# A change to a kernel

A Trainium2 kernel in Tile for eight cores. Each change is traced through the code before it is run; then its result is given, and at the end why.

## The inputs

From the reference program:

~~~python
D_MODEL = 1024
BATCH = 1
SEQ = 2048
DEPTH = 1
D_MIX = D_MODEL
D_CONV = D_MIX // 2
CONV_GROUPS = 8
CONV_WIDTH = 3
D_DELTA = D_MIX - D_CONV
DN_HEADS = 4
DN_HEAD_DIM = D_DELTA // DN_HEADS
DN_CONV_WIDTH = 4
DN_CHUNK = 64
N_GROUPS = 4
EXPERTS_PER_GROUP = 8
N_EXPERTS = N_GROUPS * EXPERTS_PER_GROUP
TOP_K = 2
D_EXPERT = D_MODEL // 4
MOE_BLOCK = 128
LN_EPS = 1e-5
RMS_EPS = 1e-6
DEEP_ALPHA = (2 * DEPTH) ** 0.25
DEEP_BETA = (8 * DEPTH) ** -0.25
IN_SPLITS = [D_CONV, D_CONV, D_CONV, 3 * D_DELTA, D_DELTA, DN_HEADS, DN_HEADS]
D_IN = sum(IN_SPLITS)
kernel_name = "hymba_conv_gdn_hiermoe_deepnorm_adaln"
_drawn_inputs = setup_float32
def setup_float32(seed: int = 0) -> dict:
    key = jax.random.key(0)
    ks = jax.random.split(key, 24)
    f32 = jnp.float32
    nrm = lambda k, shape, s: jax.random.normal(k, shape, f32) * s
    dt = jnp.exp(jax.random.uniform(ks[10], (DEPTH, DN_HEADS), f32, math.log(1e-3), math.log(1e-1)))
    return {
        "x": nrm(ks[0], (BATCH, SEQ, D_MODEL), 1.0),
        "c": nrm(ks[1], (BATCH, D_MODEL), 1.0),
        "w_ada": nrm(ks[2], (DEPTH, D_MODEL, 6 * D_MODEL), D_MODEL ** -0.5),
        "b_ada": nrm(ks[3], (DEPTH, 6 * D_MODEL), 0.01),
        "w_in": nrm(ks[4], (DEPTH, D_MODEL, D_IN), D_MODEL ** -0.5),
        "conv_w": nrm(ks[5], (DEPTH, CONV_WIDTH, D_CONV), CONV_WIDTH ** -0.5),
        "conv_norm_w": 1.0 + nrm(ks[6], (DEPTH, D_CONV), 0.01),
        "dn_conv_w": nrm(ks[7], (DEPTH, DN_CONV_WIDTH, 3 * D_DELTA), DN_CONV_WIDTH ** -0.5),
        "dn_A_log": jnp.log(jax.random.uniform(ks[8], (DEPTH, DN_HEADS), f32, 1.0, 16.0)),
        "dn_dt_bias": dt + jnp.log(-jnp.expm1(-dt)),
        "dn_norm_w": 1.0 + nrm(ks[9], (DEPTH, DN_HEAD_DIM), 0.01),
        "w_out": nrm(ks[11], (DEPTH, D_MIX, D_MODEL), D_MIX ** -0.5 * DEEP_BETA),
        "ln1_g": 1.0 + nrm(ks[12], (DEPTH, D_MODEL), 0.01),
        "ln1_b": nrm(ks[13], (DEPTH, D_MODEL), 0.01),
        "w_grp": nrm(ks[14], (DEPTH, D_MODEL, N_GROUPS), D_MODEL ** -0.5),
        "b_grp": nrm(ks[15], (DEPTH, N_GROUPS), 0.01),
        "w_exp": nrm(ks[16], (DEPTH, D_MODEL, N_EXPERTS), D_MODEL ** -0.5),
        "b_exp": nrm(ks[17], (DEPTH, N_EXPERTS), 0.01),
        "w_gate": nrm(ks[18], (DEPTH, N_EXPERTS, D_MODEL, D_EXPERT), D_MODEL ** -0.5),
        "w_up": nrm(ks[19], (DEPTH, N_EXPERTS, D_MODEL, D_EXPERT), D_MODEL ** -0.5),
        "w_down": nrm(ks[20], (DEPTH, N_EXPERTS, D_EXPERT, D_MODEL), D_EXPERT ** -0.5 * DEEP_BETA),
        "ln2_g": 1.0 + nrm(ks[21], (DEPTH, D_MODEL), 0.01),
        "ln2_b": nrm(ks[22], (DEPTH, D_MODEL), 0.01),
    }
def setup_float32(seed=0):
    import zlib
    import numpy as np
    out = dict(_drawn_inputs(seed))
    spreads = {}
    factors = {'b_ada': 3.171,
     'conv_norm_w': 8.0,
     'dn_norm_w': 8.0,
     'ln1_g': 3.837,
     'ln1_b': 3.66,
     'b_grp': 33.462,
     'b_exp': 8.0,
     'ln2_g': 30.684,
     'ln2_b': 31.103}
    for name, (base, spread) in spreads.items():
        noise = np.random.default_rng([zlib.crc32(name.encode()), seed]).standard_normal(out[name].shape)
        drawn = base * np.exp(spread * noise) if base else spread * noise
        out[name] = __import__('jax').numpy.asarray(drawn.astype(out[name].dtype))
    for name, factor in factors.items():
        out[name] = (out[name] * factor).astype(out[name].dtype)
    return out
def setup_inputs():
    return {k: jnp.asarray(v).astype(jnp.bfloat16) for k, v in setup_float32(0).items()}
~~~

## The kernel

This version passes the check below. Parts that the changes do not touch are left out, as marked.

~~~python
# ... lines 1 to 18 stand in the diff
    t = [(i == j), (i <= j)]
# ... lines 20 to 26 left out
def kernel(tc, ins, outs):
# ... lines 28 to 30 left out
    c16 = nc.inline_tensor(tab.astype(np.float16), name="c16tab")
    c32 = nc.inline_tensor(np.ascontiguousarray(tab[:, :256]), name="c32tab")
    hmask = nc.inline_tensor(np.repeat((np.arange(8) > 0).astype(np.float32)[:, None], 128, 1), name="hmasktab")
    V, S, G, T = nc.vector, nc.scalar, nc.gpsimd, nc.tensor
    def mm(o, l, r, start=True, stop=True):
        return T.matmul(o, l, r, start=start, stop=stop)
# ... lines 37 to 50 stand in the diff
        per = top.enter_context(tc.sbuf_pool(name="persist", bufs=1))
        psp = top.enter_context(tc.psum_pool(name="ps", bufs=8))
        def ps(dt=F32, n=512):
# ... lines 54 to 64 stand in the diff
        blk64 = K16[:, 9 * 128:1280]
        ident32, triu32 = K32[:, 0:128], K32[:, 128:256]
        identb = per.tile([128, 128], BF, name="identb")
        ones32 = per.tile([128, 128], F32, name="ones32")
        onesb = per.tile([128, 128], BF, name="onesb")
        modT = per.tile([128, 8, 6], F32, name="modT")
# ... lines 71 to 95 stand in the diff
                ap = ins[nm][0]
                ap = ap.rearrange("t (m p) -> (t m) p", p=128) if len(ap.shape) == 2 else ap.rearrange("(m p) -> m p", p=128)
                prow_at[nm] = rows
                S.dma_start(out=prow[rows:rows + r, :], in_=ap)
# ... lines 100 to 115 stand in the diff
            cs = p1.tile([8, 128], F32, name="cs")
            S.activation(cs[:], crow[:], ACT.Exp, scale=-1.0)
# ... lines 118 to 120 left out
            V.tensor_tensor(cs3[:], crow[:], cs[:], ALU.mult)
            pc = ps()
            cT = p1.tile([128, 8], F16, name="cT")
# ... lines 124 to 146 stand in the diff
            for k in range(8):
                T.transpose(pxh[:, 4 * k:4 * k + 3], xh[:, k * 128:(k + 1) * 128], identb[0:3, 0:3])
# ... lines 149 to 160 left out
            for k in range(8):
                src = px[k // 4][:, (k % 4) * 256:(k % 4) * 256 + 256]
                if k % 3 == 2:
                    S.activation(hT[:, k, 4:260], src, ACT.Identity, bias=modT48[:, k:k + 1], scale=s1p[:, k:k + 1])
# ... lines 165 to 176 stand in the diff
                return p1.tile([128, 2, 4], dt, name=name)
            aexp = p1.tile([128, 4], F32, name="aexp")
            sa, sb_, sg, beta, gc, ge, egc, eend, ekend, scv, scw = [sc(n) for n in ("sa", "sb_", "sg", "beta", "gc", "ge", "egc", "eend", "ekend", "scv", "scw")]
# ... lines 180 to 192 left out
            pg = ps()
# ... lines 194 to 197 left out
            V.tensor_copy(gcf, pg[:, 0:8])
            V.tensor_copy(gef, pg[:, 8:16])
            S.activation(egc[:], gc[:], ACT.Exp)
# ... lines 201 to 215 stand in the diff
                        mm(pr[:, (h2 * 2 + c) * 128:(h2 * 2 + c + 1) * 128], sg[:, c, h:h + 1].to_broadcast([128, 128]), triu32)
# ... lines 217 to 223 left out
                sl = slice(hp * 2, hp * 2 + 2)
# ... lines 225 to 228 left out
            def conv_silu(col0, dw0, dst, hp):
                raw = wk.tile([128, 2, 260], F16, name="raw", bufs=3)
                for i in range(2):
# ... lines 232 to 234 left out
                    S.copy(raw[:, i, 1:260], p[:, 0:259])
                pcv = ps()
                for i in range(2):
# ... lines 238 to 248 stand in the diff
                V.tensor_tensor(sq[:], f, f, ALU.mult)
# ... lines 250 to 257 stand in the diff
            for hp in range(2):
                conv_silu(1536, 0, qT, hp)
            for hp in range(2):
                conv_silu(2560, 8, vT, hp)
            for hp in range(2):
# ... lines 263 to 269 stand in the diff
                    h, c = hp * 2 + i // 2, i % 2
                    kk_ = kT[:, h, c * 128:c * 128 + 128]
                    mm(p[:, i * 128:i * 128 + 128], kk_, kk_)
# ... lines 273 to 278 stand in the diff
                return t[:, hp * 2:hp * 2 + 2].rearrange("p h c t -> p (h c) t")
            Tc = [None, None]
            Uc = [None, None]
            for lv in range(7):
                for hp in range(2):
# ... lines 284 to 296 left out
                    else:
# ... lines 298 to 306 left out
                        if lv < 6:
                            pt = ps()
                            for i in range(4):
                                o = pt[:, i * 128:i * 128 + 128]
                                mm(o, Z[:, i], Tc[hp][:, i], True, False)
# ... lines 312 to 318 stand in the diff
                for i in range(4):
                    h, c = hp * 2 + i // 2, i % 2
                    T.transpose(pv[:, i * 128:i * 128 + 128], vT[:, h, c * 128:c * 128 + 128], ident)
                    T.transpose(pv[:, 512 + i * 128:640 + i * 128], kT[:, h, c * 128:c * 128 + 128], ident)
# ... lines 323 to 333 stand in the diff
                    for i in range(2):
                        mm(p[:, i * 256:i * 256 + 256], Uc[hp][:, q * 2 + i], vkb[:, hp * 4 + q * 2 + i, :])
                    (S.copy if q else V.tensor_copy)(uw[:, hp * 4 + q * 2:hp * 4 + q * 2 + 2].rearrange("p a b -> p (a b)"), p[:])
# ... lines 337 to 346 left out
            for hp in range(2):
# ... lines 348 to 353 left out
                for i in range(4):
                    h, c = hp * 2 + i // 2, i % 2
                    u = hp * 4 + i
                    V.scalar_tensor_tensor(AT[:, u], ident, eend[:, c, h:h + 1], pa[:, i * 128:i * 128 + 128], ALU.mult, ALU.subtract)
                    b = pb[i // 2]
                    o = (i % 2) * 256
# ... lines 360 to 378 stand in the diff
            for hp in range(2):
# ... lines 380 to 383 left out
                V.tensor_tensor(GT[:, hp * 4:hp * 4 + 4].rearrange("p a b -> p (a b)"), qd[:, hp * 2:hp * 2 + 2].rearrange("p h t -> p (h t)"), p[:], ALU.subtract)
            zz = p1.tile([128, 4, 256], F16, name="zz", tag="dec16")
            for hp in range(2):
# ... lines 387 to 394 stand in the diff
                    m = mp * 2 + i
# ... lines 396 to 413 left out
                blkb = p1.tile([128, 128], BF, name="blkb")
                if mp == 0:
                    V.tensor_copy(blkb[:], blk64)
# ... lines 417 to 447 stand in the diff
                po = ps()
                for i in range(4):
# ... lines 450 to 453 left out
                    mm(o, Sin[:, c, h, :], GT[:, u, :], False, True)
                sq = wk.tile([128, 512], BF, name="sq")
                S.activation(sq[:], po[:], ACT.Square)
# ... lines 457 to 526 stand in the diff
        msk = p1.tile([128, 2, 32], F16, name="msk")
        for c in range(2):
# ... lines 529 to 547 stand in the diff
                T.transpose(pt[:, k * 128:k * 128 + 128], n16[:, c, k * 128:k * 128 + 128], ident)
# ... lines 549 to 590 left out
        OHa = p1.tile([128, 4, 16, CAP], F16, name="OHa", tag="OH")
# ... lines 592 to 598 stand in the diff
        lft = p1.tile([128, 2, 32], F32, name="lft")
        ovc = p1.tile([128, 1], F32, name="ovc")
        V.tensor_scalar(lft[:], pos[:], float(CAP), None, ALU.is_gt)
# ... lines 602 to 607 left out
        for j in range(4):
# ... lines 609 to 619 left out
            with tc.collective(replica_groups=G8, shared_outs=[rx[j]], sems=1) as cc:
                i0 = cc.remote_dma_broadcast_einops(rx[j], sx[:], remote_sem=cc.sems[0], rearrange="R p S k a -> S p R k a")
                cc.wait_inc(cc.sems[0], i0, acquire=[rx[j]])
# ... lines 623 to 632 left out
        for c in range(2):
            V.tensor_tensor(acc[:, c], n16[:, c], ag, ALU.mult)
            V.tensor_tensor(acc[:, c], acc[:, c], ab, ALU.add)
        for j in range(4):
            hid = wk.tile([128, 2, IT, 8, 16], F16, name="hid")
# ... lines 638 to 655 stand in the diff
                cc.wait_inc(cc.sems[0], i0, acquire=[yr[j]])
        nov = nc.values_load(ovi[0:1, 0:1], min_val=0, max_val=128)
        with tc.If(nov > 0):
# ... lines 659 to 661 left out
            with tc.For_i(0, 32, 1) as e:
                we = p1.tile([128, 6144], BF, name="we", tag="rx")
                for w, nm in enumerate(("w_gate", "w_up", "w_down")):
                    kk = 2 if w == 2 else 8
# ... lines 666 to 668 left out
                hid = wk.tile([128, 2, 256], F16, name="hidf")
                for f in range(2):
                    pg, pu = ps(), ps()
                    for q, p in ((0, pg), (1, pu)):
                        for k in range(8):
# ... lines 674 to 680 stand in the diff
                        p = ps()
                        for f in range(2):
                            o = 4096 + f * 1024 + hf * 512
                            mm(p[:], hid[:, f, c * 128:c * 128 + 128], we[:, o:o + 512], f == 0, f == 1)
                        tf = wk.tile([128, 512], F32, name="tf", bufs=1)
                        sl = slice(hf * 512, hf * 512 + 512)
# ... lines 687 to 693 stand in the diff
            for hf in range(2):
                sl = slice(hf * 512, hf * 512 + 512)
# ... lines 696 to 702 left out
            mv = wk.tile([128, 2], F32, name="mv")
            V.bn_aggr(mv[:], st[:].rearrange("p a b -> p (a b)"))
            rstd = wk.tile([128, 1], F32, name="rstd")
            rsqrt(rstd[:], mv[:, 1:2], epst[:, 1:2], rstd[:])
# ... lines 707 to 713 stand in the diff
~~~

## The check

Each version is built for the chip and then run in the instruction-level simulator with its race detector on. The run must end, and the outputs must be finite and agree with the reference within bounds. A version can fail by a data race, a semaphore race, a deadlock, NaN or inf, wrong values, a read of memory that it has not written, or a refusal by the build. The simulator fills memory that was never written with NaN and refuses most reads of bytes that still belong to an earlier tile. Tile gives a tile its slot at its first write; tiles of one tag take their slots in the order in which the code first writes them, while other ready work may be reordered; a deadlock over slots is found when the kernel is built.

## Change 1, to the kernel above

~~~diff
--- before.py
+++ after.py
@@ -1,18 +1,15 @@
 import numpy as np
 from concourse import mybir
 import concourse.bass as bass
+from concourse.libnrt import CoreAddress, get_dma_mask_from_physical, logical_to_physical_core_id
 F32, F16, BF = mybir.dt.float32, mybir.dt.float16, mybir.dt.bfloat16
 ALU, ACT = mybir.AluOpType, mybir.ActivationFunctionType
-AXES = ("core_a", "core_b", "hbm")
 G8 = [list(range(8))]
 CAP = 48
 ALPHA = 2.0 ** 0.25
 LN_EPS, RMS_EPS = 1e-5, 1e-6
 def input_shard_spec():
-    return {
-        "w_ada": (None, None, AXES),
-        "b_ada": (None, AXES),
-    }
+    return {}
 def const_tables():
     i = np.arange(128)[:, None]
     j = np.arange(128)[None, :]
@@ -37,14 +34,11 @@
     def rsqrt(o, i, eps, tmp, scale=1.0):
         S.activation(tmp, i, ACT.Ln, bias=eps, scale=scale)
         S.activation(o, tmp, ACT.Exp, scale=-0.5)
-    def silu_e(o, p, th):
+    def silu(o, p, th):
         S.activation(th, p, ACT.Exp, scale=-1.0)
-        V.tensor_scalar(th, th, 1.0, 0.5, ALU.add, ALU.mult)
+        V.tensor_scalar_add(th, th, 1.0)
         V.reciprocal(th, th)
         V.tensor_tensor(o, th, p, ALU.mult)
-    def silu(o, p, th):
-        S.activation(th, p, ACT.Tanh, scale=0.5)
-        V.scalar_tensor_tensor(o, th, 1.0, p, ALU.add, ALU.mult)
     from contextlib import ExitStack
     top = ExitStack()
     with top:
@@ -54,11 +48,10 @@
             return psp.tile([128, n], dt, name="ps", tag="ps")
         S.preload_act_table_set("natural_log_exp_and_others")
         epst = per.tile([128, 3], F32, name="epst")
-        V.memset(epst[:, 2:3], 4 * RMS_EPS)
+        V.memset(epst[:, 2:3], LN_EPS / ALPHA ** 2)
         V.memset(epst[:, 0:1], RMS_EPS)
         V.memset(epst[:, 1:2], LN_EPS)
         pid = nc.sync.partition_id()
-        pid_v = nc.vector.partition_id()
         K16 = per.tile([128, 11 * 128 + CAP], F16, name="K16")
         K32 = per.tile([128, 256], F32, name="K32")
         ident, triu = K16[:, 0:128], K16[:, 128:256]
@@ -71,25 +64,30 @@
         modT48 = modT[:].rearrange("p r i -> p (r i)")
         prm = per.tile([128, 128], F32, name="prm")
         xt = per.tile([128, 2, 1024], BF, name="xt")
-        w_out = per.tile([128, 8, 1024], BF, name="w_out", tag="w_out")
+        wo16 = per.tile([128, 8, 1024], F16, name="wo16", tag="wo16")
+        wt = [per.tile([128, 6144], BF, name=f"wt{g}", tag=f"wt{g}") for g in range(4)]
         wr = per.tile([128, 8, 36], BF, name="wr")
         yT = per.tile([128, 8, 256], F16, name="yT")
         with tc.sbuf_pool(name="ph1", bufs=1) as p1, tc.sbuf_pool(name="wk", bufs=2) as wk:
             prow = p1.tile([128, 128], BF, name="prow")
             crow = p1.tile([8, 128], BF, name="crow")
-            brow = p1.tile([6, 128], BF, name="brow")
-            wada = p1.tile([128, 8, 768], BF, name="wada", tag="big16")
-            xh = p1.tile([3, 1024], BF, name="xh", tag="ex")
-            win = p1.tile([128, 8, 3592], BF, name="win")
+            browA = p1.tile([2, 128], BF, name="browA")
+            browB = p1.tile([4, 128], BF, name="browB")
+            wadaA = p1.tile([128, 8, 256], BF, name="wadaA", tag="hT")
+            wadaB = p1.tile([128, 8, 512], BF, name="wadaB", tag="vkuw")
+            xh = p1.tile([3, 1024], BF, name="xh", tag="Lm")
+            wz = p1.tile([128, 8, 520], BF, name="wz")
             alog = p1.tile([128, 2, 4], BF, name="alog")
             hm = p1.tile([128, 1], F32, name="hm")
-            S.dma_start(out=crow[:], in_=ins["c"][0].rearrange("(k p) -> k p", p=128))
-            S.dma_start(out=K16[:], in_=c16[:, :])
-            S.dma_start(out=brow[:], in_=ins["b_ada"][0].rearrange("(k p) -> k p", p=128))
+            nc.sync.dma_start(out=crow[:], in_=ins["c"][0].rearrange("(k p) -> k p", p=128))
             wav = ins["w_ada"][0].rearrange("(k p) n -> p k n", p=128)
-            for h in range(2):
-                nc.sync.dma_start(out=wada[:, 4 * h:4 * h + 4, :], in_=wav[:, 4 * h:4 * h + 4, :])
-            S.dma_start(out=K32[:], in_=c32[:, :])
+            nc.sync.dma_start(out=wadaA[:], in_=wav[:, :, bass.ds(pid * 256, 256)])
+            nc.sync.dma_start(out=browA[:], in_=ins["b_ada"][0, bass.ds(pid * 256, 256)].rearrange("(k p) -> k p", p=128))
+            S.dma_start(out=K16[:, 0:256], in_=c16[:, 0:256])
+            for c in range(2):
+                nc.sync.dma_start(out=xt[:, c, :], in_=ins["x"][0, bass.ds(pid * 256 + c * 128, 128), :])
+            nc.sync.dma_start(out=xh[:], in_=ins["x"][0, bass.ds((pid * 256 + 2045) % 2048, 3), :])
+            nc.sync.dma_start(out=hm[:], in_=hmask[bass.ds(pid, 1), :].rearrange("o p -> p o"))
             rows = 0
             prow_at = {}
             for nm, r in (("conv_w", 12), ("dn_conv_w", 48), ("conv_norm_w", 4), ("dn_norm_w", 1), ("ln1_g", 8), ("ln1_b", 8), ("ln2_g", 8), ("ln2_b", 8)):
@@ -100,16 +98,17 @@
                 rows += r
             for i, nm in enumerate(("dn_A_log", "dn_dt_bias")):
                 S.dma_start(out=alog[:, i, :], in_=ins[nm][0:1, :].to_broadcast([128, 4]))
-            for c in range(2):
-                nc.sync.dma_start(out=xt[:, c, :], in_=ins["x"][0, bass.ds(pid * 256 + c * 128, 128), :])
-            nc.sync.dma_start(out=xh[:], in_=ins["x"][0, bass.ds((pid * 256 + 2045) % 2048, 3), :])
-            nc.sync.dma_start(out=hm[:], in_=hmask[bass.ds(pid, 1), :].rearrange("o p -> p o"))
             wiv = ins["w_in"][0].rearrange("(k p) n -> p k n", p=128)
-            for a, b in ((3072, 3592), (1536, 2048), (2048, 2560), (2560, 3072), (512, 1024), (1024, 1536), (0, 512)):
-                nc.sync.dma_start(out=win[:, :, a:b], in_=wiv[:, :, a:b])
-            nc.sync.dma_start(out=w_out[:], in_=ins["w_out"][0].rearrange("(k p) n -> p k n", p=128))
-            nc.sync.dma_start(out=wr[:, :, 0:4], in_=ins["w_grp"][0].rearrange("(k p) n -> p k n", p=128))
-            nc.sync.dma_start(out=wr[:, :, 4:36], in_=ins["w_exp"][0].rearrange("(k p) n -> p k n", p=128))
+            def wcol(col):
+                if col >= 3072:
+                    return wz, col - 3072
+                g = (2, 3, 0, 1)[col // 768]
+                return wt[g][:].rearrange("p (k n) -> p k n", k=8), col % 768
+            def load_win(a, b):
+                t, o = wcol(a)
+                nc.sync.dma_start(out=t[:, :, o:o + b - a], in_=wiv[:, :, a:b])
+            load_win(2048, 2304)
+            load_win(2304, 2560)
             V.memset(ones32[:], 1.0)
             V.memset(onesb[:], 1.0)
             V.tensor_copy(identb[:], ident)
@@ -124,23 +123,45 @@
             mm(pc[:, 0:8], cs3[:], ident[0:8, 0:8])
             V.tensor_copy(cT[:], pc[:, 0:8])
             pm = ps()
-            mm(pm[:, 0:6], brow[:], identb[0:6, 0:6], True, False)
+            mm(pm[:, 0:2], browA[:], identb[0:2, 0:2], True, False)
             for kk in range(8):
-                for i in range(6):
-                    mm(pm[:, i:i + 1], wada[:, kk, i * 128:(i + 1) * 128], cT[:, kk:kk + 1], False, kk == 7 and i == 5)
+                for i in range(2):
+                    mm(pm[:, i:i + 1], wadaA[:, kk, i * 128:(i + 1) * 128], cT[:, kk:kk + 1], False, kk == 7 and i == 1)
             mymod = p1.tile([128, 6], F32, name="mymod")
-            V.tensor_copy(mymod[:], pm[:, 0:6])
-            with tc.collective(replica_groups=G8, shared_outs=[modT[:]], sems=1) as cc:
-                inc = cc.remote_dma_broadcast_einops(modT[:], mymod[:], remote_sem=cc.sems[0], repeat="R p f -> S p R f")
-                cc.wait_inc(cc.sems[0], inc, acquire=[modT[:]])
+            modA = per.tile([128, 8, 2], F32, name="modA")
+            modB = per.tile([128, 8, 4], F32, name="modB")
+            V.tensor_copy(mymod[:, 0:2], pm[:, 0:2])
+            with tc.collective(replica_groups=G8, shared_outs=[modA[:]], sems=1) as cc:
+                inc = cc.remote_dma_broadcast_einops(modA[:], mymod[:, 0:2], remote_sem=cc.sems[0], repeat="R p f -> S p R f")
+                cc.wait_inc(cc.sems[0], inc, acquire=[modA[:]])
+            mA = modA[:].rearrange("p r i -> p (r i)")
+            mB = modB[:].rearrange("p r i -> p (r i)")
+            V.tensor_copy(modT48[:, 0:16], mA)
+            V.tensor_copy(wz[0:1, 0, 0:1], mA[0:1, 0:1])
+            nc.sync.dma_start(out=wz[:], in_=wiv[:, :, 3072:3592])
+            load_win(1536, 2048)
+            load_win(2560, 3072)
+            S.dma_start(out=K16[:, 256:], in_=c16[:, 256:])
+            S.dma_start(out=K32[:], in_=c32[:, :])
+            nc.sync.dma_start(out=wadaB[:], in_=wav[:, :, bass.ds(2048 + pid * 512, 512)])
+            nc.sync.dma_start(out=browB[:], in_=ins["b_ada"][0, bass.ds(2048 + pid * 512, 512)].rearrange("(k p) -> k p", p=128))
+            load_win(512, 768)
+            load_win(768, 1024)
+            load_win(1024, 1536)
+            load_win(0, 512)
+            nc.sync.dma_start(out=wr[:, :, 0:4], in_=ins["w_grp"][0].rearrange("(k p) n -> p k n", p=128))
+            nc.sync.dma_start(out=wr[:, :, 4:36], in_=ins["w_exp"][0].rearrange("(k p) n -> p k n", p=128))
             pp = ps()
             mm(pp[:, 0:rows], prow[0:rows, :], identb[0:rows, 0:rows])
             V.tensor_copy(prm[:, 0:rows], pp[:, 0:rows])
             at = prow_at
             diag = p1.tile([128, 60, 128], BF, name="diag")
             for n in list(range(12, 60)) + list(range(12)):
-                G.tensor_scalar_mul(diag[:, n, :], identb[:], prm[:, n:n + 1])
-            hT = p1.tile([128, 8, 260], F16, name="hT")
+                if n % 3:
+                    V.tensor_scalar(diag[:, n, :], identb[:], prm[:, n:n + 1], None, ALU.mult)
+                else:
+                    S.activation(diag[:, n, :], identb[:], ACT.Copy, scale=prm[:, n:n + 1])
+            hT = p1.tile([128, 8, 260], F16, name="hT", tag="hT")
             s1p = p1.tile([128, 8], F32, name="s1p")
             V.tensor_scalar_add(s1p[:], modT48[:, 8:16], 1.0)
             pxh = ps(BF, 1024)
@@ -165,12 +186,13 @@
                 else:
                     V.tensor_scalar(hT[:, k, 4:260], src, s1p[:, k:k + 1], modT48[:, k:k + 1], ALU.mult, ALU.add)
             def inproj(o, col):
+                w, q = wcol(col)
                 for k in range(8):
-                    mm(o, win[:, k, col:col + 128], hT[:, k, 1:260], k == 0, k == 7)
+                    mm(o, w[:, k, q:q + 128], hT[:, k, 1:260], k == 0, k == 7)
             pba = ps()
             for c in range(2):
                 for k in range(8):
-                    mm(pba[:, c * 8:c * 8 + 8], hT[:, k, 4 + c * 128:132 + c * 128], win[:, k, 3584:3592], k == 0, k == 7)
+                    mm(pba[:, c * 8:c * 8 + 8], hT[:, k, 4 + c * 128:132 + c * 128], wz[:, k, 512:520], k == 0, k == 7)
             ba = p1.tile([128, 2, 8], F32, name="ba")
             V.tensor_copy(ba[:], pba[:, 0:16].rearrange("p (c e) -> p c e", c=2))
             def sc(name, dt=F32):
@@ -201,15 +223,14 @@
             S.activation(eend[:], ge[:], ACT.Exp)
             V.tensor_tensor(ekend[:], ge[:], gc[:], ALU.subtract)
             S.activation(ekend[:], ekend[:], ACT.Exp)
-            V.tensor_scalar_mul(scv[:], beta[:], 0.5)
             V.tensor_tensor(scw[:], beta[:], egc[:], ALU.mult)
             dec16 = p1.tile([128, 4, 2, 128], F16, name="dec16")
             decT16 = p1.tile([128, 4, 2, 128], F16, name="decT16")
             erow = p1.tile([128, 4, 256], F16, name="erow")
             for hp in range(2):
                 pr = ps()
-                dec = wk.tile([128, 2, 2, 128], F32, name="dec", bufs=1)
-                decT = wk.tile([128, 2, 2, 128], F32, name="decT", bufs=1)
+                dec = wk.tile([128, 2, 2, 128], F32, name="dec", tag="th")
+                decT = wk.tile([128, 2, 2, 128], F32, name="decT", tag="th")
                 for h2 in range(2):
                     h = hp * 2 + h2
                     for c in range(2):
@@ -238,11 +259,11 @@
                     m = hp * 2 + i
                     for tap in range(4):
                         mm(pcv[:, i * 256:i * 256 + 256], diag[:, 12 + tap * 12 + dw0 + m, :], raw[:, i, 1 + tap:257 + tap], tap == 0, tap == 3)
-                th = wk.tile([128, 512], F32, name="th")
+                th = wk.tile([128, 512], F32, name="th", tag="th")
                 silu(dst[:, hp * 2:hp * 2 + 2].rearrange("p h t -> p (h t)"), pcv[:], th[:])
             qT = p1.tile([128, 4, 256], F16, name="qT")
             kT = p1.tile([128, 4, 256], F16, name="kT")
-            vT = p1.tile([128, 4, 256], F16, name="vT", tag="GT")
+            vT = p1.tile([128, 4, 256], F16, name="vT")
             def l2n(dst, hp, cst):
                 f = dst[:, hp * 2:hp * 2 + 2].rearrange("p h t -> p (h t)")
                 sq = wk.tile([128, 512], BF, name="sq")
@@ -250,8 +271,8 @@
                 p = ps()
                 mm(p[:], onesb[:], sq[:])
                 rs = wk.tile([128, 512], F16, name="rs")
-                lt = wk.tile([128, 512], F32, name="lt")
-                rsqrt(rs[:], p[:], epst[:, 2:3], lt[:])
+                lt = wk.tile([128, 512], F32, name="lt", tag="th")
+                rsqrt(rs[:], p[:], epst[:, 0:1], lt[:])
                 V.scalar_tensor_tensor(f, f, cst, rs[:], ALU.mult, ALU.mult)
             for hp in range(2):
                 conv_silu(2048, 4, kT, hp)
@@ -263,7 +284,7 @@
                 l2n(kT, hp, 1.0)
             for hp in range(2):
                 l2n(qT, hp, 128.0 ** -0.5)
-            Lm = p1.tile([128, 4, 2, 128], F16, name="Lm")
+            Lm = p1.tile([128, 4, 2, 128], F16, name="Lm", tag="Lm")
             for hp in range(2):
                 p = ps()
                 for i in range(4):
@@ -273,6 +294,63 @@
                 for i in range(4):
                     h, c = hp * 2 + i // 2, i % 2
                     V.scalar_tensor_tensor(Lm[:, h, c], p[:, i * 128:i * 128 + 128], beta[:, c, h:h + 1], dec16[:, h, c], ALU.mult, ALU.mult)
+            pm = ps()
+            mm(pm[:, 0:4], browB[:], identb[0:4, 0:4], True, False)
+            for kk in range(8):
+                for i in range(4):
+                    mm(pm[:, i:i + 1], wadaB[:, kk, i * 128:(i + 1) * 128], cT[:, kk:kk + 1], False, kk == 7 and i == 3)
+            V.tensor_copy(mymod[:, 2:6], pm[:, 0:4])
+            with tc.collective(replica_groups=G8, shared_outs=[modB[:]], sems=1) as cc:
+                inc = cc.remote_dma_broadcast_einops(modB[:], mymod[:, 2:6], remote_sem=cc.sems[0], repeat="R p f -> S p R f")
+                cc.wait_inc(cc.sems[0], inc, acquire=[modB[:]])
+            V.tensor_copy(modT48[:, 16:48], mB)
+            rowt = per.tile([128, 4, 1024], F16, name="rows")
+            rowsb = per.tile([128, 2, 1024], BF, name="rowsb")
+            vec = per.tile([128, 7, 8], F16, name="vec")
+            G2, B2 = per.tile([128, 8], F32, name="G2"), per.tile([128, 8], F32, name="B2")
+            lg, lb = prm[:, at["ln1_g"]:at["ln1_g"] + 8], prm[:, at["ln1_b"]:at["ln1_b"] + 8]
+            s2p = per.tile([128, 8], F32, name="s2p")
+            V.tensor_scalar_add(s2p[:], modT48[:, 32:40], 1.0)
+            V.tensor_tensor(G2[:], lg, s2p[:], ALU.mult)
+            V.tensor_tensor(B2[:], lb, s2p[:], ALU.mult)
+            V.tensor_tensor(B2[:], B2[:], modT48[:, 24:32], ALU.add)
+            V.tensor_scalar_mul(vec[:, 0], modT48[:, 16:24], 1.0 / ALPHA)
+            V.tensor_scalar_mul(vec[:, 1], lg, ALPHA)
+            V.tensor_scalar_mul(vec[:, 2], lb, ALPHA)
+            V.tensor_copy(vec[:, 3], modT48[:, 40:48])
+            V.tensor_copy(vec[:, 4], prm[:, at["ln2_g"]:at["ln2_g"] + 8])
+            V.tensor_copy(vec[:, 5], prm[:, at["ln2_b"]:at["ln2_b"] + 8])
+            for j in range(6):
+                for hf in range(2):
+                    p = ps()
+                    for k in range(4):
+                        mm(p[:, k * 128:k * 128 + 128], vec[:, j, hf * 4 + k:hf * 4 + k + 1].to_broadcast([128, 128]), ident)
+                    S.copy((rowt[:, j] if j < 4 else rowsb[:, j - 4])[:, hf * 512:hf * 512 + 512], p[:])
+            g1r, ag, ab, g2r, l2g, l2b = [rowt[:, j] for j in range(4)] + [rowsb[:, j] for j in range(2)]
+            wr32 = per.tile([128, 8, 36], F32, name="wr32")
+            V.tensor_copy(wr32[:], wr[:])
+            wrg = per.tile([128, 8, 36], F32, name="wrg")
+            V.tensor_tensor(wrg[:], wr32[:], G2[:].unsqueeze(2).to_broadcast([128, 8, 36]), ALU.mult)
+            whi = per.tile([128, 8, 36], F16, name="whi")
+            wlo = per.tile([128, 8, 36], F16, name="wlo")
+            V.tensor_copy(whi[:], wrg[:])
+            V.tensor_tensor(wlo[:], wrg[:], whi[:], ALU.subtract)
+            brb = per.tile([1, 36], BF, name="brb")
+            nc.sync.dma_start(out=brb[:, 0:4], in_=ins["b_grp"][0:1, :])
+            nc.sync.dma_start(out=brb[:, 4:36], in_=ins["b_exp"][0:1, :])
+            br32 = per.tile([1, 36], F32, name="br32")
+            V.tensor_copy(br32[:], brb[:])
+            pb = ps()
+            for k in range(8):
+                mm(pb[:, 0:36], B2[:, k:k + 1].to_broadcast([128, 128]), wr32[:, k], k == 0, False)
+            mm(pb[:, 0:36], ones32[0:1, :], br32[:], False, True)
+            rbias = per.tile([128, 36], F32, name="rbias")
+            V.tensor_copy(rbias[:], pb[:, 0:36])
+            for k in range(0, 8, 2):
+                w_out = wk.tile([128, 2, 1024], BF, name="w_out")
+                nc.sync.dma_start(out=w_out[:], in_=ins["w_out"][0, k * 128:k * 128 + 256].rearrange("(k p) n -> p k n", p=128))
+                for q in range(2):
+                    G.tensor_tensor(wo16[:, k + q], w_out[:, q], g1r, ALU.mult)
             def flat(t, hp):
                 return t[:, hp * 2:hp * 2 + 2].rearrange("p h c t -> p (h c t)")
             def u3(t, hp):
@@ -312,7 +390,8 @@
                                 mm(o, ident, Tc[hp][:, i], False, True)
                             (V.tensor_copy if hp else S.copy)(Tn[:].rearrange("p a b -> p (a b)"), pt[:])
                     Tc[hp], Uc[hp] = Tn, Un
-            vkb = p1.tile([128, 8, 256], F16, name="vkb")
+            vkuw = p1.tile([128, 2, 8, 256], F16, name="vkuw", tag="vkuw")
+            vkb, uw = vkuw[:, 0], vkuw[:, 1]
             ke = p1.tile([128, 8, 128], F16, name="ke")
             for hp in range(2):
                 pv = ps(F16, 1024)
@@ -323,11 +402,10 @@
                 for i in range(4):
                     h, c = hp * 2 + i // 2, i % 2
                     u = hp * 4 + i
-                    V.tensor_scalar(vkb[:, u, 0:128], pv[:, i * 128:i * 128 + 128], scv[:, c, h:h + 1], None, ALU.mult)
+                    V.tensor_scalar(vkb[:, u, 0:128], pv[:, i * 128:i * 128 + 128], beta[:, c, h:h + 1], None, ALU.mult)
                     kps = pv[:, 512 + i * 128:640 + i * 128]
                     S.activation(vkb[:, u, 128:256], kps, ACT.Copy, scale=scw[:, c, h:h + 1])
                     V.tensor_scalar(ke[:, u, :], kps, ekend[:, c, h:h + 1], None, ALU.mult)
-            uw = p1.tile([128, 8, 256], F16, name="uw")
             for hp in range(2):
                 for q in range(2):
                     p = ps()
@@ -360,19 +438,32 @@
                     S.copy(Bm[:, u], b[:, o:o + 128])
                     if c == 0:
                         V.scalar_tensor_tensor(A0[:, h], ident, eend[:, c, h:h + 1], b[:, o + 128:o + 256], ALU.mult, ALU.subtract)
-            ex = p1.tile([128, 4, 2, 128], F16, name="ex")
-            exall = p1.tile([128, 8, 4, 2, 128], F16, name="exall", tag="big16")
+            ex = p1.tile([128, 4, 2, 192], F16, name="ex")
+            exr = p1.tile([128, 8, 192], F16, name="exr")
+            Ssc = p1.tile([128, 8, 64], F16, name="Ssc")
+            Sin = p1.tile([128, 2, 4, 128], F16, name="Sin", tag="decT16")
+            S0 = p1.tile([128, 8, 64], F16, name="S0")
             pA, pB = ps(), ps()
             for h in range(4):
                 mm(pA[:, h * 128:h * 128 + 128], A0[:, h], AT[:, h * 2 + 1])
                 o = pB[:, h * 128:h * 128 + 128]
                 mm(o, AT[:, h * 2 + 1], Bm[:, h * 2], True, False)
                 mm(o, ident, Bm[:, h * 2 + 1], False, True)
-            V.tensor_copy(ex[:, :, 0, :], pA[:].rearrange("p (h t) -> p h t", h=4))
-            S.copy(ex[:, :, 1, :], pB[:].rearrange("p (h t) -> p h t", h=4))
-            with tc.collective(replica_groups=G8, shared_outs=[exall[:]], sems=1) as cc:
-                inc = cc.remote_dma_broadcast_einops(exall[:], ex[:], remote_sem=cc.sems[0], repeat="R p h a t -> S p R h a t")
-                cc.wait_inc(cc.sems[0], inc, acquire=[exall[:]])
+            V.tensor_copy(ex[:, :, 0, 0:128], pA[:].rearrange("p (h t) -> p h t", h=4))
+            S.copy(ex[:, :, 1, 0:128], pA[:].rearrange("p (h t) -> p h t", h=4))
+            V.tensor_copy(ex[:, :, :, 128:192], pB[:].rearrange("p (h a t) -> p h a t", h=4, a=2))
+            with tc.collective(replica_groups=G8, shared_outs=[exr[:]], sems=1) as cc:
+                inc = cc.remote_dma_broadcast_einops(exr[:], ex[:].rearrange("p h a t -> p (h a) t"), remote_sem=cc.sems[0], rearrange="R p S t -> S p R t")
+                cc.wait_inc(cc.sems[0], inc, acquire=[exr[:]])
+            V.memset(Ssc[:, 0], 0.0)
+            V.tensor_copy(Ssc[:, 1], exr[:, 0, 128:192])
+            for r in range(1, 7):
+                p = ps()
+                mm(p[:, 0:64], exr[:, r, 0:128], Ssc[:, r])
+                V.tensor_tensor(Ssc[:, r + 1], p[:, 0:64], exr[:, r, 128:192], ALU.add)
+            with tc.collective(replica_groups=G8, shared_outs=[S0[:]], sems=1) as cc:
+                inc = cc.remote_dma_broadcast_einops(S0[:], Ssc[:], remote_sem=cc.sems[0], rearrange="R p S t -> S p R t")
+                cc.wait_inc(cc.sems[0], inc, acquire=[S0[:]])
             GT = p1.tile([128, 8, 128], F16, name="GT")
             qd = p1.tile([128, 4, 256], F16, name="qd", tag="Lm")
             V.tensor_tensor(qd[:], qT[:], erow[:], ALU.mult)
@@ -387,8 +478,8 @@
                 pz = [ps(), ps()]
                 for i in range(2):
                     inproj(pz[i][:, 0:259], 3072 + (hp * 2 + i) * 128)
-                    th = wk.tile([128, 512], F32, name="th")
-                    silu_e(zz[:, hp * 2 + i, :], pz[i][:, 3:259], th[:, 0:256])
+                    th = wk.tile([128, 512], F32, name="th", tag="th")
+                    silu(zz[:, hp * 2 + i, :], pz[i][:, 3:259], th[:, 0:256])
             for mp in range(2):
                 y1 = wk.tile([128, 2, 256], F16, name="y1")
                 for i in range(2):
@@ -417,31 +508,26 @@
                     blk_keep = blkb
                 mm(p[:], blk_keep[:], sq[:])
                 rs = wk.tile([128, 512], F32, name="rs32", bufs=1)
-                lt = wk.tile([128, 512], F32, name="lt")
+                lt = wk.tile([128, 512], F32, name="lt", tag="th")
                 rsqrt(rs[:], p[:], epst[:, 0:1], lt[:])
                 for i in range(2):
                     m = mp * 2 + i
                     V.scalar_tensor_tensor(yT[:, m, :], y1[:, i, :], prm[:, at["conv_norm_w"] + m:at["conv_norm_w"] + m + 1], rs[:, i * 256:i * 256 + 256], ALU.mult, ALU.mult)
-            Sall = p1.tile([128, 8, 4, 128], F16, name="Sall")
-            V.memset(Sall[:, 0], 0.0)
-            V.tensor_copy(Sall[:, 1], exall[:, 0, :, 1, :])
-            for r in range(1, 7):
-                p = ps()
-                for h in range(4):
-                    o = p[:, h * 128:h * 128 + 128]
-                    mm(o, ident, exall[:, r, h, 1, :], True, False)
-                    mm(o, exall[:, r, h, 0, :], Sall[:, r, h, :], False, True)
-                V.tensor_copy(Sall[:, r + 1].rearrange("p h t -> p (h t)"), p[:])
-            Sin = p1.tile([128, 2, 4, 128], F16, name="Sin", tag="decT16")
-            V.tensor_copy(Sin[:, 0].rearrange("p h t -> p (h t)"), Sall[:].rearrange("p r h t -> p (r h t)")[:, bass.ds(pid_v * 512, 512)])
+            wexp = [None] * 4
+            def load_expert(j):
+                wexp[j] = per.tile([128, 6144], BF, name=f"wexp{j}", tag=f"wt{j}")
+                for w, nm in enumerate(("w_gate", "w_up", "w_down")):
+                    nc.sync.dma_start(out=wexp[j][:, w * 2048:w * 2048 + 2048].rearrange("p (k n) -> p k n", k=2 if w == 2 else 8),
+                                      in_=ins[nm][0, bass.ds(pid * 4 + j, 1)].rearrange("o (k p) n -> p (o k) n", p=128))
+            for j in range(4):
+                load_expert(j)
+            S.copy(Sin[:, 0].rearrange("p h t -> p (h t)"), S0[:].rearrange("p r t -> p (r t)"))
             p = ps()
             for h in range(4):
                 o = p[:, h * 128:h * 128 + 128]
                 mm(o, ident, Bm[:, h * 2], True, False)
                 mm(o, AT[:, h * 2], Sin[:, 0, h], False, True)
             S.copy(Sin[:, 1].rearrange("p h t -> p (h t)"), p[:])
-            nwh = p1.tile([128, 1], F32, name="nwh")
-            V.tensor_scalar_mul(nwh[:], prm[:, at["dn_norm_w"]:at["dn_norm_w"] + 1], 0.5)
             ones128 = p1.tile([128, 128], BF, name="ones128")
             V.memset(ones128[:], 1.0 / 128.0)
             for hp in range(2):
@@ -457,70 +543,22 @@
                 p = ps()
                 mm(p[:], ones128[:], sq[:])
                 rs = wk.tile([128, 512], F32, name="rs32", bufs=1)
-                lt = wk.tile([128, 512], F32, name="lt")
+                lt = wk.tile([128, 512], F32, name="lt", tag="th")
                 rsqrt(rs[:], p[:], epst[:, 0:1], lt[:])
-                t1 = wk.tile([128, 512], F32, name="lt")
-                V.scalar_tensor_tensor(t1[:], po[:], nwh[:, 0:1], rs[:], ALU.mult, ALU.mult)
+                t1 = wk.tile([128, 512], F32, name="t1", tag="th")
+                V.scalar_tensor_tensor(t1[:], po[:], prm[:, at["dn_norm_w"]:at["dn_norm_w"] + 1], rs[:], ALU.mult, ALU.mult)
                 V.tensor_tensor(yT[:, 4 + hp * 2:6 + hp * 2].rearrange("p h t -> p (h t)"), t1[:], zz[:, hp * 2:hp * 2 + 2].rearrange("p h t -> p (h t)"), ALU.mult)
         moe(tc, nc, ins, out, per, psp, ps, mm, locals())
 def moe(tc, nc, ins, out, per, psp, ps, mm, E):
     V, S, G, T = nc.vector, nc.scalar, nc.gpsimd, nc.tensor
-    yT, w_out, xt, modT48, prm, at, rsqrt, epst, ident, ident32, ones32 = [E[n] for n in ("yT", "w_out", "xt", "modT48", "prm", "at", "rsqrt", "epst", "ident", "ident32", "ones32")]
-    wr, K16, pid = E["wr"], E["K16"], E["pid"]
+    yT, wo16, xt, prm, rsqrt, epst, ident, identb, ones32 = [E[n] for n in ("yT", "wo16", "xt", "prm", "rsqrt", "epst", "ident", "identb", "ones32")]
+    ag, ab, g2r, l2g, l2b, G2, B2, whi, wlo, rbias, wexp = [E[n] for n in ("ag", "ab", "g2r", "l2g", "l2b", "G2", "B2", "whi", "wlo", "rbias", "wexp")]
+    K16, pid = E["K16"], E["pid"]
     iota = K16[:, 1280:1280 + CAP]
     ones16 = K16[:, 1280 + CAP:1408 + CAP]
     triu = K16[:, 128:256]
     IT = CAP // 16
     with tc.sbuf_pool(name="m1", bufs=1) as p1, tc.sbuf_pool(name="mw", bufs=2) as wk:
-        wgu = p1.tile([128, 2, 4, 8, 256], BF, name="wgu", tag="big32")
-        wg, wu = wgu[:, 0], wgu[:, 1]
-        wd = p1.tile([128, 4, 2, 1024], BF, name="wd")
-        for e in range(4):
-            nc.sync.dma_start(out=wg[:, e], in_=ins["w_gate"][0, bass.ds(pid * 4 + e, 1)].rearrange("o (k p) n -> p (o k) n", p=128))
-            nc.sync.dma_start(out=wu[:, e], in_=ins["w_up"][0, bass.ds(pid * 4 + e, 1)].rearrange("o (k p) n -> p (o k) n", p=128))
-            nc.sync.dma_start(out=wd[:, e], in_=ins["w_down"][0, bass.ds(pid * 4 + e, 1)].rearrange("o (k p) n -> p (o k) n", p=128))
-        rows = p1.tile([128, 4, 1024], F16, name="rows")
-        rowsb = p1.tile([128, 2, 1024], BF, name="rowsb")
-        vec = p1.tile([128, 7, 8], F32, name="vec")
-        G2, B2 = p1.tile([128, 8], F32, name="G2"), p1.tile([128, 8], F32, name="B2")
-        lg, lb = prm[:, at["ln1_g"]:at["ln1_g"] + 8], prm[:, at["ln1_b"]:at["ln1_b"] + 8]
-        s2p = p1.tile([128, 8], F32, name="s2p")
-        V.tensor_scalar_add(s2p[:], modT48[:, 32:40], 1.0)
-        V.tensor_tensor(G2[:], lg, s2p[:], ALU.mult)
-        V.tensor_tensor(B2[:], lb, s2p[:], ALU.mult)
-        V.tensor_tensor(B2[:], B2[:], modT48[:, 24:32], ALU.add)
-        V.tensor_copy(vec[:, 0], modT48[:, 16:24])
-        V.tensor_scalar_mul(vec[:, 1], lg, ALPHA)
-        V.tensor_scalar_mul(vec[:, 2], lb, ALPHA)
-        V.tensor_copy(vec[:, 3], modT48[:, 40:48])
-        V.tensor_copy(vec[:, 4], prm[:, at["ln2_g"]:at["ln2_g"] + 8])
-        V.tensor_copy(vec[:, 5], prm[:, at["ln2_b"]:at["ln2_b"] + 8])
-        for j in range(6):
-            for hf in range(2):
-                p = ps()
-                for k in range(4):
-                    mm(p[:, k * 128:k * 128 + 128], vec[:, j, hf * 4 + k:hf * 4 + k + 1].to_broadcast([128, 128]), ident32)
-                S.copy((rows[:, j] if j < 4 else rowsb[:, j - 4])[:, hf * 512:hf * 512 + 512], p[:])
-        g1r, ag, ab, g2r, l2g, l2b = [rows[:, j] for j in range(4)] + [rowsb[:, j] for j in range(2)]
-        wr32 = p1.tile([128, 8, 36], F32, name="wr32")
-        V.tensor_copy(wr32[:], wr[:])
-        wrg = p1.tile([128, 8, 36], F32, name="wrg")
-        V.tensor_tensor(wrg[:], wr32[:], G2[:].unsqueeze(2).to_broadcast([128, 8, 36]), ALU.mult)
-        whi = p1.tile([128, 8, 36], F16, name="whi")
-        wlo = p1.tile([128, 8, 36], F16, name="wlo")
-        V.tensor_copy(whi[:], wrg[:])
-        V.tensor_tensor(wlo[:], wrg[:], whi[:], ALU.subtract)
-        brb = p1.tile([1, 36], BF, name="brb")
-        nc.sync.dma_start(out=brb[:, 0:4], in_=ins["b_grp"][0:1, :])
-        nc.sync.dma_start(out=brb[:, 4:36], in_=ins["b_exp"][0:1, :])
-        br32 = p1.tile([1, 36], F32, name="br32")
-        V.tensor_copy(br32[:], brb[:])
-        pb = ps()
-        for k in range(8):
-            mm(pb[:, 0:36], B2[:, k:k + 1].to_broadcast([128, 128]), wr32[:, k], k == 0, False)
-        mm(pb[:, 0:36], ones32[0:1, :], br32[:], False, True)
-        rbias = p1.tile([128, 36], F32, name="rbias")
-        V.tensor_copy(rbias[:], pb[:, 0:36])
         n16 = p1.tile([128, 2, 1024], F16, name="n16")
         nTs = p1.tile([128, 2, 8, 128], F16, name="nTs")
         gts = p1.tile([128, 2, 32], F32, name="gts")
@@ -529,19 +567,21 @@
             pm = [ps(), ps()]
             for k in range(8):
                 for hf in range(2):
-                    mm(pm[hf][:], yT[:, k, c * 128:c * 128 + 128], w_out[:, k, hf * 512:hf * 512 + 512], k == 0, k == 7)
-            t = wk.tile([128, 1024], F32, name="t", bufs=1)
+                    mm(pm[hf][:], yT[:, k, c * 128:c * 128 + 128], wo16[:, k, hf * 512:hf * 512 + 512], k == 0, False)
+            for hf in range(2):
+                mm(pm[hf][:], identb[:], xt[:, c, hf * 512:hf * 512 + 512], False, True)
             st = wk.tile([128, 2, 6], F32, name="st")
             for hf in range(2):
                 sl = slice(hf * 512, hf * 512 + 512)
-                V.tensor_tensor(t[:, sl], pm[hf][:], g1r[:, sl], ALU.mult)
-                V.scalar_tensor_tensor(t[:, sl], xt[:, c, sl], ALPHA, t[:, sl], ALU.mult, ALU.add)
-                V.bn_stats(st[:, hf], t[:, sl])
+                V.bn_stats(st[:, hf], pm[hf][:])
             mv = wk.tile([128, 2], F32, name="mv")
             V.bn_aggr(mv[:], st[:].rearrange("p a b -> p (a b)"))
             rstd = wk.tile([128, 1], F32, name="rstd")
-            rsqrt(rstd[:], mv[:, 1:2], epst[:, 1:2], rstd[:])
-            V.tensor_scalar(n16[:, c], t[:], mv[:, 0:1], rstd[:, 0:1], ALU.subtract, ALU.mult)
+            rsqrt(rstd[:], mv[:, 1:2], epst[:, 2:3], rstd[:])
+            nmr = wk.tile([128, 1], F32, name="nmr")
+            V.scalar_tensor_tensor(nmr[:], mv[:, 0:1], -1.0, rstd[:], ALU.mult, ALU.mult)
+            V.tensor_scalar(n16[:, c, 0:512], pm[0][:], mv[:, 0:1], rstd[:, 0:1], ALU.subtract, ALU.mult)
+            S.activation(n16[:, c, 512:1024], pm[1][:], ACT.Identity, bias=nmr[:, 0:1], scale=rstd[:, 0:1])
             nT = nTs[:, c]
             pt = ps(F16, 1024)
             for k in range(8):
@@ -592,7 +632,7 @@
         OH = [OHa[:, j] for j in range(4)]
         rxa = p1.tile([128, 4, 8, 8, CAP], F16, name="rxa", tag="rx")
         rx = [rxa[:, j] for j in range(4)]
-        yra = per.tile([128, 2, IT, 1024], F16, name="yra", tag="w_out")
+        yra = E["per"].tile([128, 2, IT, 1024], F16, name="yra", tag="wo16")
         yrb = p1.tile([128, 2, IT, 1024], F16, name="yrb")
         yr = [(yra, yrb)[j // 2][:, j % 2] for j in range(4)]
         PT = p1.tile([128, 4, IT, 256], F16, name="PT")
@@ -638,18 +678,21 @@
             for f in range(2):
                 pg, pu = ps(), ps()
                 for k in range(8):
-                    mm(pg[:, 0:8 * CAP], wg[:, j, k, f * 128:f * 128 + 128], rx[j][:, :, k, :], k == 0, k == 7)
+                    mm(pg[:, 0:8 * CAP], wexp[j][:, k * 256 + f * 128:k * 256 + f * 128 + 128], rx[j][:, :, k, :], k == 0, k == 7)
                 for k in range(8):
-                    mm(pu[:, 0:8 * CAP], wu[:, j, k, f * 128:f * 128 + 128], rx[j][:, :, k, :], k == 0, k == 7)
+                    mm(pu[:, 0:8 * CAP], wexp[j][:, 2048 + k * 256 + f * 128:2048 + k * 256 + f * 128 + 128], rx[j][:, :, k, :], k == 0, k == 7)
                 th = wk.tile([128, 8 * CAP], F32, name="th2")
-                S.activation(th[:], pg[:, 0:8 * CAP], ACT.Silu)
+                S.activation(th[:], pg[:, 0:8 * CAP], ACT.Exp, scale=-1.0)
+                V.tensor_scalar_add(th[:], th[:], 1.0)
+                V.reciprocal(th[:], th[:])
+                V.tensor_tensor(th[:], th[:], pg[:, 0:8 * CAP], ALU.mult)
                 V.tensor_tensor(hid[:, f].rearrange("p i s a -> p s i a"), th[:].rearrange("p (s i a) -> p s i a", s=8, i=IT), pu[:, 0:8 * CAP].rearrange("p (s i a) -> p s i a", s=8, i=IT), ALU.mult)
             ys = wk.tile([128, IT, 1024], F16, name="ys")
             for i in range(IT):
                 for hf in range(2):
                     p = ps()
                     for f in range(2):
-                        mm(p[:], hid[:, f, i].rearrange("p s a -> p (s a)"), wd[:, j, f, hf * 512:hf * 512 + 512], f == 0, f == 1)
+                        mm(p[:], hid[:, f, i].rearrange("p s a -> p (s a)"), wexp[j][:, 4096 + f * 1024 + hf * 512:4096 + f * 1024 + hf * 512 + 512], f == 0, f == 1)
                     (S.copy if hf else V.tensor_copy)(ys[:, i, hf * 512:hf * 512 + 512], p[:])
             with tc.collective(replica_groups=G8, shared_outs=[yr[j]], sems=1) as cc:
                 i0 = cc.remote_dma_broadcast_einops(yr[j], ys[:], remote_sem=cc.sems[0], rearrange="R (S a) i f -> S (R a) i f", sizes={"a": 16, "S": 8, "R": 8})
@@ -674,7 +717,7 @@
                             o = q * 2048 + k * 256 + f * 128
                             mm(p[:, 0:256], we[:, o:o + 128], hT2[:, k, :], k == 0, k == 7)
                     th = wk.tile([128, 8 * CAP], F32, name="th2")
-                    S.activation(th[:, 0:256], pg[:, 0:256], ACT.Silu)
+                    E["silu"](th[:, 0:256], pg[:, 0:256], th[:, 0:256])
                     V.tensor_tensor(hid[:, f], th[:, 0:256], pu[:, 0:256], ALU.mult)
                 for c in range(2):
                     for hf in range(2):
@@ -687,7 +730,7 @@
                         V.scalar_tensor_tensor(tf[:], p[:], gcol[:, c:c + 1], g2r[:, sl], ALU.mult, ALU.mult)
                         V.tensor_tensor(acc[:, c, sl], acc[:, c, sl], tf[:], ALU.add)
         ob = p1.tile([128, 2, 1024], BF, name="ob")
-        oall = p1.tile([128, 8, 2, 1024], BF, name="oall", tag="big32")
+        oall = [E["per"].tile([128, 2, 2, 1024], BF, name=f"oall{q}", tag=f"wt{q}") for q in range(4)]
         for c in range(2):
             st = wk.tile([128, 2, 6], F32, name="st")
             t = wk.tile([128, 1024], F32, name="t", bufs=1)
@@ -707,7 +750,20 @@
             V.tensor_scalar(t[:], t[:], mv[:, 0:1], rstd[:, 0:1], ALU.subtract, ALU.mult)
             V.tensor_tensor(t[:], t[:], l2g, ALU.mult)
             V.tensor_tensor(ob[:, c], t[:], l2b, ALU.add)
-        with tc.collective(replica_groups=G8, shared_outs=[oall[:]], sems=1) as cc:
-            i0 = cc.remote_dma_broadcast_einops(oall[:], ob[:], remote_sem=cc.sems[0], repeat="R p c f -> S p R c f")
-            cc.wait_inc(cc.sems[0], i0, acquire=[oall[:]])
-        nc.sync.dma_start(out=out[0].rearrange("(r c p) f -> p r c f", r=8, p=128), in_=oall[:])
+        with tc.collective(replica_groups=G8, shared_outs=[o[:] for o in oall], sems=2) as cc:
+            for arm in tc.SwitchCoreId([mybir.EngineType.Pool], n=128):
+                base = arm.logical - arm.logical % 8
+                phys = [logical_to_physical_core_id(base + r, arm.node_id_4) for r in range(8)]
+                masks = [get_dma_mask_from_physical(ph, phys[0]) for ph in phys]
+                me = arm.logical % 8
+                peer = CoreAddress.from_physical(phys[0])
+                for c in range(2):
+                    cc.remote_dma(oall[me // 2][:, me % 2, c], ob[:, c], remote_sem=cc.sems[c], pid=peer.pnc, routing_id=peer.rid, dma_engine_mask=masks[me])
+                if me == 0:
+                    for c in range(2):
+                        cc.wait_inc(cc.sems[c], sum(bin(m).count("1") for m in masks), acquire=[o[:] for o in oall])
+        rank = nc.partition_id()
+        with tc.If(rank == 0):
+            for c in range(2):
+                for q in range(4):
+                    nc.sync.dma_start(out=out[0].rearrange("(r c p) f -> p r c f", r=8, p=128)[:, 2 * q:2 * q + 2, c], in_=oall[q][:, :, c])
~~~

### Trace

1. The diff, in order.
 - Header: imports core-address helpers and drops `AXES`; `input_shard_spec` returns `{}`.
 - `silu`: becomes the exp form; `silu_e` goes. `epst[:, 2:3]` becomes `LN_EPS / ALPHA ** 2`; `pid_v` goes.
 - Weights: `w_out` becomes `wo16` (tag `wo16`); `win` becomes `wt[0..3]` and `wz`; `wada` is split into A (tag `hT`) and B (tag `vkuw`); `xh` takes tag `Lm`. Loads are reordered.
 - adaLN: two collectives, into `modA` and `modB`. `diag` moves from G to V and S.
 - `dec`, `decT`, `th`, `lt`, `t1` share tag `th`. `vT` loses tag `GT`. `scv` loses its write. Rows and router constants move ahead of the MoE.
 - State scan: each core scans one (head, half); new `exr`, `Ssc`, `S0`.
 - Experts: `wexp` on tags `wt0..3`. LN1 reads PSUM. Silu in the MoE uses Exp.
 - Tail: `oall` on tags `wt0..3`, sent to rank 0 by `remote_dma` with two semaphores; rank 0 alone stores.

2. adaLN indices. With no shard spec, `w_ada` is whole, so `wav[:, :, bass.ds(pid * 256, 256)]` gives core r columns 256r..256r+255. `modA[p, r, i]` is then modulation block 2r+i; r=0 gives 0,1 and r=7 gives 14,15. `modT48[:, 0:16]` receives them. Part B starts at 2048 = 16*128; core r supplies blocks 16+4r+i, and r=7 ends at 47. `modT48[:, 16:48]` receives those. Reads before B touch only 0:16 (`s1p` and the shift). Reads of 16:48 come after the second copy in code order.

3. Do the bias matmuls keep their sums? `mm(pm[:, 0:2], browA[:], identb[0:2, 0:2], True, False)` writes both columns with start, and every later matmul accumulates on them. PSUM's `first_mm` clears bits across the bank, as the Trainium skill's PSUM page says, but here only the first matmul starts. Part B does the same over four columns, all covered.

4. `wcol`. Columns 0..767 map to wt2, 768..1535 to wt3, 1536..2303 to wt0, 2304..3071 to wt1. Loads: (2048,2304) fills wt0 512:768; (2304,2560) wt1 0:256; (1536,2048) wt0 0:512; (2560,3072) wt1 256:768; (512,768) wt2 512:768; (768,1024) wt3 0:256; (1024,1536) wt3 256:768; (0,512) wt2 0:512. All 6144 columns of each tile are filled once. 768 is six blocks of 128, so no `inproj` block crosses a tile. `wz[:, k, 512:520]` is columns 3584:3592, filled by the 3072:3592 load. The one-element `V.tensor_copy(wz[0:1, 0, 0:1], ...)` is a write that the DMA overwrites whole; Tile's WAW edge orders them.

5. Constants loaded in parts. Could something read K16 past 256 or K32 before the later DMA in code order? The printed readers before it use `ident` only: `identb`, and `pc` with `ident[0:8, 0:8]`. Lines 118 to 120 lie in that stretch, unseen, within the silu of `c`. `triu32`, `blk64`, `iota` are read later. Closed on the printed lines.

6. The factor of two. The old `silu` gave 2·silu, balanced by `4 * RMS_EPS` in `l2n` and `scv = 0.5·beta` for v. The new one gives silu; `l2n` uses `epst[:, 0:1]`, and `vkb` uses `beta`. The old `silu_e` gave 2·silu for `zz`, balanced by `nwh`; both go. `scv` now has no printed reader left. Exp(-p) overflows only below about -88; the gate inputs are O(10), so no inf is expected.

7. Tags and slots. `hT`: wadaA, then hT; wadaA's last reader is the `pm` matmul, which precedes the first write of hT. `vkuw`: wadaB is read before the modB collective; `vkuw` is first written after the solver. `Lm`: `xh`, `Lm`, `qd`; the transposes of `xh` come earlier. `th` has two slots: `dec` and `decT` take both for hp=0, and hp=1 waits for their readers, which do not depend on hp=1. Later, `lt` and `t1` coexist at most as two, and `lt` ends at `rsqrt`. `Sin` on `decT16` is still first written after the GT stage. No cycle is seen.

8. `wt` reuse. `load_expert` follows the conv loop, the last user of `inproj` below column 3072; `zz` uses `wz`. Tile makes wexp wait for the last matmul on wt. `oall[q]` follows wexp[q], whose last readers are the j loop's matmuls. `wexp[j]` offsets: gate k*256, up 2048+k*256, down 4096+f*1024; these match the three 2048-wide loads.

9. Space. Removed at ph1: `win` 57,472 bytes, the `big16` slot 16,384, `Sall` 8,192, and about 8 KiB of th/lt/dec slots. Added: wt 49,152, `wz` 8,320, the w_out pairs 8,192, rows and router about 16 KiB, exr/Ssc/S0 5,120, vT 2,048, `ex` 1,024. That is about 90,300 removed against 90,200 added: flat. In the MoE stage, wgu and wd (49,152) leave m1 as wt enters per, and rows move across. The absolute total cannot be formed, but growth is about nil.

10. Scan. `ex[:, h, a]` holds A_h in 0:128 and columns 64a..64a+63 of B_h. `"R p S t -> S p R t"` gives core s=2h+a every rank's pair. r=1: `Ssc[:, 1]` is B of rank 0, and `Ssc[:, 2] = A_1·Ssc1 + B_1`. r=6 writes `Ssc[:, 7]`; slot 0 is zeroed, so all eight are written. The return exchange puts core s's column for rank R into `S0[:, s]` there; flattening (r t) gives h*128 + a*64 + t, which `Sin[:, 0]` expects. Each V add has one PSUM input, legal.

11. LN1. `wo16 = w_out·g1/ALPHA`, plus x through `identb`, is the old t divided by ALPHA; eps/ALPHA² makes the normalised value equal. The fp16 rounding of wo16 is of the order of the old fp16 `g1r` rounding. `bn_stats` reads 512 fp32 of one bank. `nmr = -mean·rstd` is right for ACT's scale-then-bias. G reads and writes only SBUF for wo16.

12. Names in `moe`: ident32, modT48, at, wr and pid-related unpacking change; the printed reads are covered (`pid`, `K16`, `identb`, `silu` through E). Lines 549 to 590 are unseen.

13. Tail. Core `me` writes `oall[me // 2][:, me % 2, c]`: me=0 gives tile 0 half 0; me=5 tile 2 half 1; me=7 tile 3 half 1; shapes [128, 1024]. Could one wait be met by the other half's increments? c=0 and c=1 have separate semaphores, and rank 0 waits for all mask bits of all eight senders, so only the full count passes. Both waits precede the store. Peers writing before rank 0 frees wexp would be a race; `shared_outs` names all four tiles, as other collectives name reused slots.

14. Store: `[:, 2 * q:2 * q + 2, c]` and `oall[q][:, :, c]` are both [128, 2, 1024], and 2×4 stores cover out. Would the other cores' `out` be compared? Only rank 0 writes it now; the printed check speaks of outputs without naming a core. This stays open, and the Trainium skill does not say.

15. Weighing. No printed line gives a certain fault. The riskiest new access is rank 0's read of `oall`, closed by the two `cc.wait_inc(cc.sems[c], sum(...))` lines over all senders; the rank-0-only store and the hand-made switch are the residual risk. The forecast is a pass.

Verdict before the run: it passes the check (chance of passing: 70 in 100).

### Result

The version passed the check.

## Why change 1 passed

A near version read memory that it had not written, or went out of bounds:

~~~text
concourse.bass_interp.WorkerFailure: Worker process crashed during simulation: 2 (exit code 1), 3 (exit code 1), 5 (exit code 1), 8 (exit code 1)
Worker 2 raised RuntimeError: Attempt to read data for sbuf tensor oall0_2550 (id: 290) accessed memory that's potentially conflicting with
- wexp0_1642 (line 518, id: 198)
(The other workers' errors are in this exception's `raised`, and on stderr.)
~~~

From that version to this one:

~~~diff
--- before.py
+++ after.py
@@ -763,5 +763,7 @@
                     for c in range(2):
                         cc.wait_inc(cc.sems[c], sum(bin(m).count("1") for m in masks), acquire=[o[:] for o in oall])
-        for c in range(2):
-            for q in range(4):
-                nc.sync.dma_start(out=out[0].rearrange("(r c p) f -> p r c f", r=8, p=128)[:, 2 * q:2 * q + 2, c], in_=oall[q][:, :, c])
+        rank = nc.partition_id()
+        with tc.If(rank == 0):
+            for c in range(2):
+                for q in range(4):
+                    nc.sync.dma_start(out=out[0].rearrange("(r c p) f -> p r c f", r=8, p=128)[:, 2 * q:2 * q + 2, c], in_=oall[q][:, :, c])
~~~

The place most likely to break is the final store out of `oall`. Every arm sends `ob` with `pid=peer.pnc` taken from `phys[0]`, so only rank 0's `oall` tiles are ever filled. On the other seven cores those slots still hold the experts: `oall[q]` is allocated with `tag=f"wt{q}"`, the tag of `wexp`.

The line that keeps it right is `with tc.If(rank == 0):` around the four-by-two `nc.sync.dma_start` stores. Only the core whose tiles were written reads them. On rank 0, the `acquire=[o[:] for o in oall]` in both `cc.wait_inc` calls makes that later read wait for the announced counts; `wait_inc` itself executes nothing by default.

The near version lacked the guard, and every core ran the store. Its message says that reading `oall0_2550` conflicts with `wexp0_1642`, on worker 2 (workers 3, 5 and 8 crashed too, their errors not printed): a core reading an `oall` whose bytes still belong to the earlier tile. The difference between the two versions is only the `rank` line and the `tc.If`. The rule, refusal of bytes that belong to an earlier tile, comes from the stated check and the message.

On a chip. No chip run of this version is shown, and a pass in the simulator leaves that open.

The trace in hindsight. The forecast was right, but step 13 closed the wait without the guard, and step 14 treated the rank-0-only store as a doubt about comparing outputs, not as the line preventing a stale read; the cause was reached in part.

Step 13's "Both waits precede the store" is loose: `wait_inc` executes nothing by default; the acquired read waits. Step 15 repeats this, and it calls rank 0's read of `oall` the riskiest, where the near version shows that the read on the cores whose `oall` is never written is the one that fails.

Step 9's conclusion of about nil growth holds, but its sums are slightly off at "That is about 90,300 removed against 90,200 added": its "about 8 KiB of th/lt/dec slots" is 2×2,048 for lt plus 2×2,048 for dec and decT, 8,192, so its removals sum to 90,240, and its listed additions, with 16 KiB taken as 16,384, sum to 90,240 too. What it leaves out is neutral or small: `w_out` to `wo16`, and `vkb` with `uw` into `vkuw`, keep their sizes, and `browA`, `modA` and the like are small.

The result settles step 14's doubt: storing on rank 0 alone is accepted. Steps 5 and 12 rested on left-out lines.

To carry over. When an all-to-all gather becomes a send to one core, check that every later read of the receiving tiles is confined to that core, above all when the tiles reuse an earlier tile's slots.
